# A change to a kernel

A Trainium2 kernel in raw Bass. Each change is traced through the code before it is run; then its result is given, and at the end why.

## The inputs

From the reference program:

~~~python
D_MODEL = 1024
BATCH = 1
SEQ = 512
DEPTH = 2
CHUNK = 64
Q_BLOCK = 128
N_MIXERS = 2
ATTN_HEADS = 8
ATTN_HEAD_DIM = 64
ATTN_WIDTH = ATTN_HEADS * 2 * ATTN_HEAD_DIM
ROPE_DIM = ATTN_HEAD_DIM // 4
ROPE_THETA = 500000.0
CONV_WIDTH = 3
CONV_CH = D_MODEL
D_FF = -(-8 * D_MODEL // (3 * 256)) * 256
ALPHA = (2 * DEPTH) ** 0.25
BETA = (8 * DEPTH) ** -0.25
N_ATTN_LAYERS = (DEPTH + 1) // 2
N_CONV_LAYERS = DEPTH // 2
LN_EPS = 1e-5
NEG_INF = -1e30
DEPTH_2 = 1
N_HEADS_ATTN = 8
N_KV_HEADS = 2
HEAD_DIM_ATTN = 64
ATTN_GROUP = N_HEADS_ATTN // N_KV_HEADS
WINDOW = 128
ATTN_BLOCK = WINDOW
N_REL_BUCKETS = 32
REL_MAX_DISTANCE = 128
N_HEADS_MLSTM = 4
HEAD_DIM_MLSTM = 128
MLSTM_CHUNK = 64
CONV_WIDTH_2 = 5
ATTN_Q_W = N_HEADS_ATTN * HEAD_DIM_ATTN
ATTN_KV_W = N_KV_HEADS * HEAD_DIM_ATTN
MLSTM_W = N_HEADS_MLSTM * HEAD_DIM_MLSTM
MLSTM_GATE_W = 2 * 2 * N_HEADS_MLSTM
MERGE_W = 2 * D_MODEL
D_IN_PROJ = sum(IN_SPLITS)
N_GROUPS = 4
EXPERTS_PER_GROUP = 8
TOP_K_EXPERT = 2
def setup_inputs(seed=0):
    out = dict(first_inputs(seed))
    for name, value in second_inputs(seed + 1).items():
        if name != "x":
            out[name + "_2"] = value
    return out
def setup_inputs(seed=0):
    import zlib
    import numpy as np
    out = dict(_drawn_inputs(seed))
    spreads = {}
    factors = {'attn_lambda_q2': 5.712,
     'attn_subln_g': 2.909,
     'norm1_g_2': 3.376,
     'attn_q_gain_2': 6.664,
     'attn_k_gain_2': 7.375,
     'attn_sink_2': 8.0,
     'mlstm_conv_b_2': 18.733,
     'mlstm_out_gain_2': 4.933,
     'merge_b_2': 7.072,
     'norm2_g_2': 2.704,
     'b_router_group_2': 3.343,
     'b_router_expert_2': 3.149}
    for name, (base, spread) in spreads.items():
        noise = np.random.default_rng([zlib.crc32(name.encode()), seed]).standard_normal(out[name].shape)
        drawn = base * np.exp(spread * noise) if base else spread * noise
        out[name] = __import__('jax').numpy.asarray(drawn.astype(out[name].dtype))
    for name, factor in factors.items():
        out[name] = (out[name] * factor).astype(out[name].dtype)
    return out
~~~

## The kernel

This version passes the check below. Parts that the changes do not touch are left out, as marked.

~~~python
import math
from contextlib import ExitStack, contextmanager
import numpy as np
import concourse.bass as bass
from concourse import mybir
F32 = mybir.dt.float32
F32R = mybir.dt.float32r
I32 = mybir.dt.int32
U32 = mybir.dt.uint32
ALU = mybir.AluOpType
ACT = mybir.ActivationFunctionType
AX_X = mybir.AxisListType.X
P = 128
SEQ = 512
TILES = SEQ // P
D = 1024
DC = D // P
BANKF = 512
# ... lines 19 to 23 left out
D_FF = 2816
FC = D_FF // P
ALPHA = 4.0 ** 0.25
LN_EPS = 1e-5
RMS_EPS = 1e-6
# ... lines 29 to 34 left out
BUCKETS = 32
# ... lines 36 to 56 left out
RING = 4
# ... lines 58 to 63 stand in the diff
        counts = (2, 2, 1, 2, 1) if n == 5 else (2, 2, 2, 2)
# ... lines 65 to 71 left out
class Count:
    def __init__(self, sem):
        self.sem, self.start, self.n, self.first = sem, 0, 0, 0
    def add(self, k=1):
        self.n += k
        return self.now
    @property
    def now(self):
        return self.start + self.n
    def mod(self, m):
        return (self.first + self.n) % m
# ... lines 83 to 86 left out
    first = {c: c.now for c in per}
# ... lines 88 to 94 left out
        c.start, c.n, c.first = first[c] + n * k, 0, first[c] + n * k
# ... lines 96 to 102 left out
def build(nc, A, out):
    ctx = ExitStack()
    with ctx:
        base = (nc.sbuf_base + 63) // 64 * 64
        at = [base]
        def place(name, shape, dt, where=at):
            size = int(np.prod(shape[1:])) * 4
            t = nc.alloc_sbuf_tensor_at(name, shape, dt, offset=where[0])
            where[0] += (size + 31) // 32 * 32
            return t
        def sem(name):
            return ctx.enter_context(nc.semaphore(name))
        wraw = place("wraw", [P, RING, 2, BANKF], F32)
        whi = place("whi", [P, RING, 2, BANKF], F32R)
        wlo = place("wlo", [P, RING, 2, BANKF], F32R)
# ... lines 118 to 129 stand in the diff
        arena = at[0]
        aa = [arena]
# ... lines 132 to 142 left out
        oss = place("oss", [P, U1], F32, aa)
        orstd = place("orstd", [P, U1], F32, aa)
# ... lines 145 to 158 stand in the diff
        v2 = place("v2", [P, TILES, KVW], F32, ad)
# ... lines 160 to 162 left out
        tail = ad[0]
# ... lines 164 to 188 left out
        uhi = place("uhi", [P, DC, SEQ], F32R, au)
        ulo = place("ulo", [P, DC, SEQ], F32R, au)
# ... lines 191 to 235 left out
        before = gb[:, 1, 384:512]
# ... lines 237 to 239 left out
        g3 = place("g3", [P, D], F32, [af[0]])
# ... lines 241 to 244 left out
        x2d = nc.dram_tensor("x2d", [SEQ, D], F32, kind="Internal").ap()
        ps = ctx.enter_context(nc.psum_tensor("ps", [P, 8, BANKF], F32))
        w_loaded = [sem(f"w_loaded{s}") for s in range(RING)]
        w_hi = sem("w_hi")
        w_lo = sem("w_lo")
        w_used = sem("w_used")
        acc_free = sem("acc_free")
        tile_full = sem("tile_full")
        ms_ready = sem("ms_ready")
        sd_ready = sem("sd_ready")
        xn_ready = sem("xn_ready")
        xt_full = sem("xt_full")
        xt_hi = sem("xt_hi")
        xt_lo = sem("xt_lo")
        const_in = sem("const_in")
        x_in = sem("x_in")
        gb_in = sem("gb_in")
# ... lines 262 to 265 left out
        rope_done = sem("rope_done")
# ... lines 267 to 281 left out
        ol_ready = sem("ol_ready")
        side_ready = sem("side_ready")
        k_hi = sem("k_hi")
        k_lo = sem("k_lo")
# ... lines 286 to 340 left out
        u_lo = sem("u_lo")
        x2_stored = [sem(f"x2_stored{n}") for n in range(2)]
# ... lines 343 to 376 left out
        wo = A["attn_w_o"][0].rearrange("(k p) n -> p k n", p=P)
        block = ctx.enter_context(nc.Block())
        @block.sync
        def _(sp):
# ... lines 381 to 388 left out
            def load(parts):
                j = pair[0]
                slot_free(j)
                for dst, src in parts(j % RING):
                    sp.dma_start(dst, src).then_inc(w_loaded[j % RING], 16)
                pair[0] += 1
            def moe_loads(sp):
                wx = A["l_expert"]
                sp.wait_ge(w_used, pair[0])
                def load_experts(ea, eb, i=None):
                    for s in range(SLOTS):
                        if i is not None:
                            sp.wait_ge(m_used, i * SLOTS + (s + 1))
                        src = wx[bass.ds(eb if s % 2 else ea, 1), s // 2, :, :].rearrange("e p n -> p (e n)")
# ... lines 403 to 409 stand in the diff
                def expert(n):
                    return sp.value_load(be[0:1, bass.ds(n, 1)], min_val=0, max_val=EXPERTS - 1)
                with sp.Fori(0, more) as i:
                    load_experts(expert(i * 2 + 2), expert(i * 2 + 3), i)
                sp.wait_ge(y_stored, more * 16 + 32)
                for t in range(TILES):
# ... lines 416 to 432 stand in the diff
                    for u in range(RING):
                        s = (j0 + u) % RING
                        sp.wait_ge(w_hi, g * RING + (j0 + u - RING + 1))
                        sp.wait_ge(w_lo, g * RING + (j0 + u - RING + 1))
# ... lines 437 to 439 left out
            def ffn_stream(layer):
                wg = A["ffn_w_gate"][layer].rearrange("(k p) n -> p k n", p=P)
                wu = A["ffn_w_up"][layer].rearrange("(k p) n -> p k n", p=P)
                wd = A["ffn_w_down"][layer].rearrange("(k p) n -> p k n", p=P)
# ... lines 444 to 455 stand in the diff
                for k in range(0, chunks, 2):
# ... lines 457 to 463 stand in the diff
            block_stream(w2, COL_K, 2 * KVW)
# ... lines 465 to 470 left out
            wbm = A["w_branch_mlstm_2"][0].rearrange("(k p) n -> p k n", p=P)
# ... lines 472 to 478 stand in the diff
        def _(act):
            loads = [Count(w_loaded[s]) for s in range(RING)]
            hi, step = Count(w_hi), Count(act_step)
# ... lines 482 to 521 stand in the diff
            act.dma_start(sinx[:, :, :, :], A["c_sin"]).then_inc(const_in, 16)
            for n, name in enumerate(("q1", "k1", "q2", "k2")):
                act.dma_start(lamv[:, n, :], A[f"attn_lambda_{name}"][0].partition_broadcast(P)).then_inc(const_in, 16)
            act.dma_start(gsub[:, 0:1], A["attn_subln_g"][0].rearrange("(e a) -> e a", a=1)).then_inc(const_in, 16)
            act.dma_start(gb[:, 0, :], A["ln1_g"][0].partition_broadcast(P)).then_inc(gb_in, 16)
# ... lines 527 to 538 left out
            act.wait_ge(lam_prod, 1)
# ... lines 540 to 545 stand in the diff
                    nk = (u // HEADS + 1) * P
# ... lines 547 to 549 left out
                    for c in range(2):
                        act.activation(prob[:, u % 2, c, 0:nk], ps[:, 2 * (u % 2) + c, 0:nk], ACT.Exp,
                                       bias=nmax[:, u % 2, c:c + 1],
# ... lines 553 to 560 left out
                if k >= 4:
# ... lines 562 to 564 left out
                    if u:
# ... lines 566 to 571 stand in the diff
                act.wait_ge(on_turned, b + 1)
# ... lines 573 to 580 stand in the diff
            free.add(6)
            def next_norm(g, b):
                act.dma_start(gb[:, 0, :], g.partition_broadcast(P)).then_inc(gb_in, 16)
                if b is not None:
                    act.dma_start(gb[:, 1, :], b.partition_broadcast(P)).then_inc(gb_in, 16)
            def product_groups(n, dmas, cols, take, keep, next_split):
                per = {c: RING for c in (hi, used)} | {c: 1 for c in (free, kh, side)}
                per |= {c: 16 * dmas for c in loads}
                def body(g, following):
# ... lines 590 to 596 left out
                    act.wait_ge(acc_free, free.add())
                    keep(g).then_inc(k_hi, 1)
# ... lines 599 to 617 stand in the diff
            product_groups(
# ... lines 619 to 632 stand in the diff
            act.dma_start(cut[:, :, :], A["c_cut"]).then_inc(vec_in, 16)
            n2s = Count(n2_sd)
            def root2(cols):
                act.wait_ge(n2_ms, n2s.now + 1)
# ... lines 637 to 724 left out
            for half in range(2):
                for _ in range(RING):
                    split()
                act.wait_ge(u_sum, half + 1)
                act.copy(uhi[:, 4 * half:4 * half + 4, :], mgs[:, 4 * half:4 * half + 4, :]).then_inc(u_hi, 1)
            for _ in range(RING):
                split()
# ... lines 732 to 738 stand in the diff
            more = act.value_load(be[0:1, UNITS:UNITS + 1], min_val=EXPERTS // 2 - 1, max_val=PAIRS - 1)
            def keep_tokens(n):
                act.wait_ge(xg_turned, n + 1)
                act.copy(mx[:, :, :].rearrange("p (b c) n -> p b (c n)", b=2), ps[:, 4:6, :]).then_inc(mx_ready, 1)
# ... lines 743 to 753 left out
# ... lines 754 to 779 stand in the diff
# ... lines 780 to 782 left out
            pool.tensor_tensor(gwlo[:, :, :, 0:4], g4, gwhi[:, :, :, 0:4].bitcast(F32), ALU.subtract).then_inc(gw_split, 1)
# ... lines 784 to 836 left out
        def _(dve):
            step = Count(dve_step)
            used, free, tfull = Count(w_used), Count(acc_free), Count(tile_full)
            ms, xn, xtlo = Count(ms_ready), Count(xn_ready), Count(xt_lo)
            gbs = Count(gb_in)
            def run(ins, count=step):
                ins.then_inc(count.sem, 1)
# ... lines 844 to 881 stand in the diff
# ... lines 882 to 958 left out
            def o_low(b):
                dve.wait_ge(oh_ready, b + 1)
                hiv = xhi[:, :, b * P:(b + 1) * P].rearrange("p (b c) n -> p b c n", b=2)
                lov = xlo[:, :, b * P:(b + 1) * P].rearrange("p (b c) n -> p b c n", b=2)
# ... lines 963 to 969 left out
# ... lines 970 to 976 stand in the diff
                    par = free.mod(2)
                    dve.wait_ge(w_used, used.add(RING))
# ... lines 979 to 981 left out
# ... lines 982 to 988 stand in the diff
                                                     ps[:, 4 * par + 2:4 * par + 4, :].rearrange("p b n -> p (b n)"), ALU.mult),
# ... lines 990 to 996 stand in the diff
            per_step = {step: 4}
# ... lines 998 to 1005 left out
            product_groups(
# ... lines 1007 to 1030 stand in the diff
            def head_norm(v, s, n, cols):
# ... lines 1032 to 1179 left out
            for half in range(2):
                ga_, gm_ = mgs[:, 4 * half:4 * half + 4, :], mgs[:, 8 + 4 * half:12 + 4 * half, :]
                for g in (ga_, gm_):
                    par = free.mod(2)
                    dve.wait_ge(w_used, used.add(2))
                    run(dve.tensor_tensor(g, g, ps[:, 4 * par:4 * par + 4, :], ALU.mult), free)
# ... lines 1186 to 1204 stand in the diff
            tok4 = lambda v, n: v.unsqueeze(1).to_broadcast([P, TILES, n])
# ... lines 1206 to 1317 left out
        def _(pe):
            pair = Count(w_used)
            xt = Count(xt_full)
            free, klo, xlow, xnr = Count(acc_free), Count(k_lo), Count(xt_lo), Count(xn_ready)
            def pair_ready(ahead=0):
                pe.wait_ge(w_lo, pair.now + 1 + ahead)
            def three(dst, ahi, alo, bhi, blo, start, stop):
                pe.matmul(dst, ahi, bhi, start=start, stop=False)
                pe.matmul(dst, ahi, blo, start=False, stop=False)
                return pe.matmul(dst, alo, bhi, start=False, stop=stop)
# ... lines 1328 to 1339 stand in the diff
                        for t in range(TILES):
                            tok = slice(t * P, (t + 1) * P)
# ... lines 1342 to 1345 left out
            def feature_group(banks, chunks=DC, first=0):
                par = free.mod(2)
                if free.first + free.n >= 2:
# ... lines 1349 to 1354 stand in the diff
                        for b in range(banks):
                            f = slice(b * P, (b + 1) * P)
                            mm = three(ps[:, 4 * par + b, :], whi[:, s, c, f], wlo[:, s, c, f],
                                       xhi[:, first + k, :], xlo[:, first + k, :], k == 0, k == chunks - 1)
# ... lines 1359 to 1402 stand in the diff
                               rows[0:BUCKETS + 1, 1, :], start=True, stop=True)
# ... lines 1404 to 1406 left out
            pe.wait_ge(const_in, 16 * 8)
# ... lines 1408 to 1414 stand in the diff
                token_group()
# ... lines 1416 to 1460 left out
            for b in range(TILES):
                pe.wait_ge(on_ready, b + 1)
# ... lines 1463 to 1479 stand in the diff
                token_group(cols)
# ... lines 1481 to 1610 left out
            pe.wait_ge(ym_lo, 1)
# ... lines 1612 to 1621 stand in the diff
                for k in range(DC):
# ... lines 1623 to 1696 left out
    half, exact = BUCKETS // 2, BUCKETS // 4
# ... lines 1698 to 1724 left out
        np.repeat(a.astype(np.float32).reshape(TILES, P, 1, HALF), 8, axis=2).transpose(1, 0, 2, 3))
# ... lines 1726 to 1741 left out
        for kind in range(2):
# ... lines 1743 to 1763 left out
    A = {name: nc.dram_tensor(name, a.shape, mybir.dt.from_np(a.dtype), kind="ExternalInput").ap()
         for name, a in arrays.items()}
# ... lines 1766 to 1769 left out
~~~

## The check

Each version is built for the chip and then run in the instruction-level simulator with its race detector on. The run must end, and the outputs must be finite and agree with the reference within bounds. A version can fail by a data race, a semaphore race, a deadlock, NaN or inf, wrong values, a read of memory that it has not written, or a refusal by the build. The simulator fills memory that was never written with NaN and refuses most reads of bytes that still belong to an earlier tile.

## Change 1, to the kernel above

~~~diff
--- before.py
+++ after.py
@@ -58,6 +58,7 @@
 U1 = TILES * HEADS
 PARTS = (5, 4, 5, 4, 5, 4, 5)
 KM, VM, OM, MG = 0, 1, 2, 3
+CONV_ORDER = (2, 3, 0, 1)
 def schedule():
     steps = []
     for g, n in enumerate(PARTS):
@@ -118,12 +119,14 @@
         xhi = place("xhi", [P, DC, SEQ], F32R)
         xlo = place("xlo", [P, DC, SEQ], F32R)
         hres = place("hres", [P, TILES, D], F32)
+        at_scr = at[0]
         scr = place("scr", [P, 2, D], F32)
         gb = place("gb", [P, 2, D], F32)
         ident = place("ident", [P, P], F32)
         stats = place("stats", [P, TILES, 2, 6], F32)
         mv = place("mv", [P, TILES, 2], F32)
         rstd = place("rstd", [P, TILES], F32)
+        epsc = place("epsc", [P, 2], F32)
         nmax = place("nmax", [P, 2, 2], F32)
         lsum = place("lsum", [P, 2, 2], F32)
         rsum = place("rsum", [P, 2, 2], F32)
@@ -145,14 +148,23 @@
         rl = place("rl", [P, U1, 2], F32, aa)
         ratio = place("ratio", [P, 2], F32, aa)
         gsub = place("gsub", [P, 2], F32, aa)
+        at_free = aa[0]
+        assert at_free + 8192 <= nc.sbuf_usable_end
         af = [arena]
         hhi = place("hhi", [P, FC, SEQ], F32R, af)
         hlo = place("hlo", [P, FC, SEQ], F32R, af)
+        down_hi = [hhi[:, 2 * i:2 * i + 2, :] for i in range(RING)]
+        down_lo = [hlo[:, 2 * i:2 * i + 2, :] for i in range(RING)]
+        wo_at = (at_scr, at_free, arena, arena + 8192)
+        wo_hi = [place(f"wo_hi{i}", [P, 2, BANKF], F32R, [wo_at[i]])[:, :, :] for i in range(RING)]
+        wo_lo = [place(f"wo_lo{i}", [P, 2, BANKF], F32R, [wo_at[i] + 4096])[:, :, :] for i in range(RING)]
         ac = [arena]
         yhi = place("yhi", [P, DC, SEQ], F32R, ac)
         ylo = place("ylo", [P, DC, SEQ], F32R, ac)
         upad = place("upad", [P, 2 + SEQ], F32, ac)
         cw = place("cw", [P, 3, DC], F32, ac)
+        cout_hi = [place(f"cout_hi{i}", [P, 2, BANKF], F32R, ac)[:, :, :] for i in range(RING)]
+        cout_lo = [place(f"cout_lo{i}", [P, 2, BANKF], F32R, ac)[:, :, :] for i in range(RING)]
         ad = [arena]
         q2T = place("q2T", [P, HEADS // 2, SEQ], F32, ad)
         k2T = place("k2T", [P, KVH, SEQ], F32, ad)
@@ -403,7 +415,7 @@
                         sp.dma_start(wexp[s][:, :], src).then_inc(m_loaded[s], 16)
                 load_experts(0, 1)
                 for t in range(TILES):
-                    sp.wait_ge(xn_ready, 16 + t + 1)
+                    sp.wait_ge(xn_ready, 32 + 2 * (t + 1))
                     sp.dma_start(x2d[t * P:(t + 1) * P, :], scr[:, t % 2, :]).then_inc(x2_stored[t % 2], 16)
                 sp.wait_ge(routed, 1)
                 more = sp.value_load(be[0:1, UNITS:UNITS + 1], min_val=EXPERTS // 2 - 1, max_val=PAIRS - 1)
@@ -416,17 +428,18 @@
                     for k in range(TOP):
                         sp.dma_start(wexp[2 * t + k][:, 0:D], y2d[k * SEQ + t * P:k * SEQ + (t + 1) * P, :]).then_inc(y_in[t], 16)
                 for t in range(TILES):
-                    sp.wait_ge(xn_ready, 20 + t + 1)
+                    sp.wait_ge(xn_ready, 40 + t + 1)
                     sp.dma_start(out[0, t * P:(t + 1) * P, :], hres[:, t, :]).then_inc(out_done, 16)
                 sp.wait_ge(out_done, 16 * TILES)
-            def rows_stream(w, chunks):
-                for k in range(0, chunks, 2):
-                    for half in range(2):
-                        load(lambda s: [(wraw[:, s, :, :], w[:, k:k + 2, half * BANKF:(half + 1) * BANKF])])
+            def rows_stream(w, chunks, tail, halves):
+                steps = [(k, half) for k in range(0, chunks - tail, 2) for half in range(2)]
+                steps += [(k, half) for half in halves for k in range(chunks - tail, chunks, 2)]
+                for k, half in steps:
+                    load(lambda s: [(wraw[:, s, :, :], w[:, k:k + 2, half * BANKF:(half + 1) * BANKF])])
             for g in range(6):
                 for k in range(0, DC, 2):
                     load(lambda s: [(wraw[:, s, :, :], wq[:, k:k + 2, g * BANKF:(g + 1) * BANKF])])
-            rows_stream(wo, DC)
+            rows_stream(wo, DC, DC, (0, 1))
             def looped(n, parts):
                 j0 = pair[0]
                 with sp.Fori(0, n) as g:
@@ -444,12 +457,12 @@
                 H = BANKF // 2
                 looped(FC // 2, lambda g, u, s: [(wraw[:, s, :, part * H:(part + 1) * H], w[:, 2 * u:2 * u + 2, bass.ds(g * H, H)])
                                                  for part, w in enumerate((wg, wu))])
-                rows_stream(wd, FC)
+                rows_stream(wd, FC, 2 * RING, (1, 0))
             ffn_stream(0)
             wc = A["conv_w_in"][0].rearrange("(k p) (three n) -> p k three n", p=P, three=3)
             looped(DC, lambda g, u, s: [(wraw[:, s, :, part * P:(part + 1) * P], wc[:, 2 * u:2 * u + 2, part, bass.ds(g * P, P)])
                                         for part in range(3)])
-            rows_stream(A["conv_w_out"][0].rearrange("(k p) n -> p k n", p=P), DC)
+            rows_stream(A["conv_w_out"][0].rearrange("(k p) n -> p k n", p=P), DC, DC, (1, 0))
             ffn_stream(1)
             w2 = A["w_in_2"][0].rearrange("(k p) n -> p k n", p=P)
             def block_stream(w, c0, cols, chunks=DC):
@@ -457,7 +470,7 @@
                     load(lambda s: [(wraw[:, s, :, 0:cols], w[:, k:k + 2, c0:c0 + cols])])
             block_stream(w2, COL_Q, QW)
             sp.wait_ge(rel_stored, 16)
-            sp.wait_ge(xn_ready, 16)
+            sp.wait_ge(xn_ready, 32)
             for h in range(HEADS):
                 src = relrows[h, P - 1:P - 1 + P * (NREL - 1)].rearrange("(q c) -> q c", c=NREL - 1)[:, 0:3 * P]
                 sp.dma_start(relb[:, h, :], src).then_inc(relb_in, 16)
@@ -472,7 +485,7 @@
             for half in range(2):
                 block_stream(wba, half * BANKF, BANKF, 4)
                 block_stream(wbm, half * BANKF, BANKF, 4)
-            rows_stream(A["w_out_2"][0].rearrange("(k p) n -> p k n", p=P), DC)
+            rows_stream(A["w_out_2"][0].rearrange("(k p) n -> p k n", p=P), DC, RING, (0, 1))
             moe_loads(sp)
             return
         @block.scalar
@@ -482,40 +495,36 @@
             used = Count(w_used)
             xthi = Count(xt_hi)
             sd = Count(sd_ready)
-            def split(cols=BANKF, dmas=1, slot=None):
+            def split(cols=BANKF, dmas=1, behind=RING, dst=None):
                 s = hi.mod(RING)
                 act.wait_ge(w_loaded[s], loads[s].add(16 * dmas))
-                if hi.first + hi.n >= RING:
-                    act.wait_ge(w_used, hi.now - (RING - 1))
-                act.copy(whi[:, s, :, 0:cols], wraw[:, s, :, 0:cols]).then_inc(w_hi, 1)
+                if dst is None and hi.first + hi.n >= RING:
+                    act.wait_ge(w_used, hi.now - (behind - 1))
+                act.copy(whi[:, s, :, 0:cols] if dst is None else dst, wraw[:, s, :, 0:cols]).then_inc(w_hi, 1)
                 hi.add()
             def xt_split(t):
-                act.wait_ge(xt_full, xthi.now + 1)
-                act.copy(xhi[:, :, t * P:(t + 1) * P].rearrange("p (b c) n -> p b c n", b=2),
-                         ps[:, 2 * t:2 * t + 2, :].rearrange("p b (c n) -> p b c n", c=4)).then_inc(xt_hi, 1)
-                xthi.add()
-            def roots(t):
-                t_ = t
-                act.wait_ge(ms_ready, sd.now + 1)
-                act.activation(rstd[:, t:t + 1], mv[:, t, 1:2], ACT.Sqrt).then_inc(sd_ready, 1)
-                sd.add()
-            def norm_tail(next_split, per_tile=1):
-                for _ in range(per_tile):
-                    roots(0)
-                for _ in range(per_tile):
-                    roots(1)
-                xt_split(0)
-                for _ in range(per_tile):
-                    roots(2)
-                xt_split(1)
-                for _ in range(per_tile):
-                    roots(3)
-                next_split()
-                next_split()
-                xt_split(2)
-                xt_split(3)
-                next_split()
-                next_split()
+                for b in range(2):
+                    act.wait_ge(xt_full, xthi.now + 1)
+                    act.copy(xhi[:, 4 * b:4 * b + 4, t * P:(t + 1) * P],
+                             ps[:, 2 * t + b, :].rearrange("p (c n) -> p c n", c=4)).then_inc(xt_hi, 1)
+                    xthi.add()
+            def roots(t, kinds):
+                for kind in kinds:
+                    act.wait_ge(ms_ready, sd.now + 1)
+                    act.activation(rstd[:, t:t + 1], mv[:, t, 1:2], ACT.Sqrt, bias=epsc[:, kind:kind + 1],
+                                   scale=1.0 if kind == 0 else 1.0 / D).then_inc(sd_ready, 1)
+                    sd.add()
+            def norm_tail(next_split, kinds=(0,), order=(0, 1, 2, 3)):
+                roots(order[0], kinds)
+                roots(order[1], kinds)
+                xt_split(order[0])
+                xt_split(order[1])
+                roots(order[2], kinds)
+                for _ in range(RING):
+                    next_split()
+                xt_split(order[2])
+                roots(order[3], kinds)
+                xt_split(order[3])
             act.dma_start(ident[:, :], A["c_ident"]).then_inc(const_in, 16)
             act.dma_start(hres[:, :, :], A["x"][0].rearrange("(t p) d -> p t d", p=P)).then_inc(x_in, 16)
             act.dma_start(cosx[:, :, :, :], A["c_cos"]).then_inc(const_in, 16)
@@ -540,6 +549,9 @@
             act.activation(lams[:, 2:4], lams[:, 0:2], ACT.Exp).then_inc(lam_exp, 1)
             for _ in range(RING):
                 split()
+            act.wait_ge(rope_done, 4)
+            split(dst=wo_hi[0])
+            split(dst=wo_hi[1])
             for k in range(U1 + 4):
                 if k < U1:
                     u = k
@@ -566,6 +578,8 @@
                         act.wait_ge(o_sq, u)
                     act.activation(osq[:, :], otok[:, b, h * P:(h + 1) * P], ACT.Square,
                                    accum_out=oss[:, u:u + 1]).then_inc(o_sq, 1)
+            split(dst=wo_hi[2])
+            split(dst=wo_hi[3])
             act.wait_ge(oms_ready, 1)
             act.activation(orstd[:, :], oss[:, :], ACT.Sqrt).then_inc(osd_ready, 1)
             for b in range(TILES):
@@ -573,8 +587,6 @@
                 act.activation(xhi[:, :, b * P:(b + 1) * P].rearrange("p (b c) n -> p b c n", b=2),
                                ps[:, 2 * b:2 * b + 2, :].rearrange("p b (c n) -> p b c n", c=4),
                                ACT.Identity, scale=gsub[:, 1:2]).then_inc(oh_ready, 1)
-            for _ in range(RING):
-                split()
             used.add(24 + 8)
             free, kh = Count(acc_free), Count(k_hi)
             side = Count(side_ready)
@@ -599,19 +611,25 @@
                     kh.add()
                 groups(act, n - 1, per, lambda g: body(g, lambda: split(cols=cols, dmas=dmas)))
                 body(n - 1, next_split)
-            def ffn(next_split, per_tile=1):
+            def ffn(next_split, kinds=(0,)):
                 product_groups(
                     FC // 2, 2, BANKF,
                     lambda par: act.activation(scr[:, 0, :], ps[:, 4 * par:4 * par + 2, :].rearrange("p b n -> p (b n)"), ACT.Silu),
                     lambda g: act.copy(hhi[:, bass.ds(g * 2, 2), :].rearrange("p c n -> p (c n)"), scr[:, 1, :]),
                     lambda: split())
-                for _ in range(FC - RING):
+                first = hi.now - RING
+                for _ in range(FC - 3 * RING):
                     split()
+                for i in range(RING):
+                    act.wait_ge(w_used, first + 2 * (i + 1))
+                    split(dst=down_hi[i])
+                for _ in range(RING):
+                    split(behind=2 * RING)
                 used.add(FC)
-                norm_tail(next_split, per_tile)
-            norm_tail(lambda: split(dmas=2))
+                norm_tail(next_split, kinds)
+            norm_tail(lambda: split(dmas=2, behind=2 * RING))
             next_norm(A["ln2_g"][0], A["ln2_b"][0])
-            ffn(lambda: split(cols=3 * P, dmas=3))
+            ffn(lambda: split(cols=3 * P, dmas=3, behind=2 * RING))
             next_norm(A["ln1_g"][1], A["ln1_b"][1])
             for k in range(3):
                 act.dma_start(cw[:, k, :], A["l_conv_w"][:, k, :]).then_inc(cw_in, 16)
@@ -619,14 +637,14 @@
                 DC, 3, 3 * P,
                 lambda par: act.copy(scr[:, 0, 0:SEQ], ps[:, 4 * par + 2, :]),
                 lambda g: act.copy(yhi[:, bass.ds(g, 1), :].rearrange("p c n -> p (c n)"), scr[:, 1, 0:SEQ]),
-                lambda: split())
-            for _ in range(DC - RING):
-                split()
+                lambda: split(dst=cout_hi[hi.n % RING]))
+            for _ in range(RING):
+                split(behind=2 * RING)
             used.add(DC)
-            norm_tail(lambda: split(dmas=2))
+            norm_tail(lambda: split(dmas=2, behind=2 * RING), order=CONV_ORDER)
             next_norm(A["ln2_g"][1], A["ln2_b"][1])
             act.dma_start(g3[:, :], A["norm1_g_2"][0].partition_broadcast(P)).then_inc(g3_in, 16)
-            ffn(lambda: split(), 2)
+            ffn(lambda: split(behind=2 * RING), (0, 1))
             act.dma_start(gb[:, 0, :], A["norm2_g_2"][0].partition_broadcast(P)).then_inc(gb_in, 16)
             act.dma_start(gwraw[:, :, :], A["w_in_2"][0].rearrange("(k p) n -> p k n", p=P)[:, :, COL_GATE:COL_MG]).then_inc(gw_in, 16)
             act.dma_start(vecs[:, :], A["l_vecs"]).then_inc(vec_in, 16)
@@ -732,7 +750,7 @@
             act.dma_start(rwraw[:, :, :], A["l_router"].rearrange("(k p) n -> p k n", p=P)).then_inc(route_in, 16)
             act.dma_start(gb[:, 1, 256:648], A["c_route"]).then_inc(route_in, 16)
             act.dma_start(rbias, A["l_router_b"].partition_broadcast(P)).then_inc(route_in, 16)
-            norm_tail(lambda: None)
+            norm_tail(lambda: None, (1,))
             act.wait_ge(e_arg, 1)
             act.activation(earg[:, :, :], earg[:, :, :], ACT.Exp).then_inc(e_exp, 1)
             act.wait_ge(routed, 1)
@@ -754,26 +772,35 @@
         @block.gpsimd
         def _(pool):
             lo = Count(w_lo)
-            def split(cols=BANKF, slot=None):
+            def split(cols=BANKF, dst=None):
                 s = lo.mod(RING)
                 pool.wait_ge(w_hi, lo.now + 1)
-                pool.tensor_tensor(wlo[:, s, :, 0:cols], wraw[:, s, :, 0:cols],
-                                   whi[:, s, :, 0:cols].bitcast(F32), ALU.subtract).then_inc(w_lo, 1)
+                h, l = dst or (whi[:, s, :, 0:cols], wlo[:, s, :, 0:cols])
+                pool.tensor_tensor(l, wraw[:, s, :, 0:cols], h.bitcast(F32), ALU.subtract).then_inc(w_lo, 1)
                 lo.add()
+            def extra_splits(his, los):
+                for dst in zip(his, los):
+                    split(dst=dst)
             def splits(n, cols=BANKF):
                 with turns(pool, n // RING, {lo: RING}):
                     for _ in range(RING):
                         split(cols)
                 for _ in range(n % RING):
                     split(cols)
-            splits(6 * 4 + 8)
-            splits(FC // 2 * 4 + FC)
+            splits(6 * 4 + 4)
+            extra_splits(wo_hi, wo_lo)
+            splits(FC // 2 * 4 + FC - 2 * RING)
+            extra_splits(down_hi, down_lo)
+            splits(RING)
             splits(DC * 4, 3 * P)
-            splits(8)
-            splits(FC // 2 * 4 + FC)
+            extra_splits(cout_hi, cout_lo)
+            splits(RING)
+            splits(FC // 2 * 4 + FC - 2 * RING)
+            extra_splits(down_hi, down_lo)
+            splits(RING)
             splits(4)
             pool.wait_ge(gw_in, 16)
-            pool.wait_ge(xn_ready, 4 * 4)
+            pool.wait_ge(xn_ready, 4 * 8)
             pool.memset(gwhi[:, :, :, :].bitcast(F32), 0.0).then_inc(pool_step, 1)
             pool.memset(gwlo[:, :, :, :].bitcast(F32), 0.0).then_inc(pool_step, 1)
             pool.wait_ge(pool_step, 2)
@@ -844,38 +871,47 @@
                 dve.wait_ge(count.sem, count.add())
             relk = Count(rel_kept)
             def xt_low(t):
-                dve.wait_ge(xt_hi, xtlo.now + 1)
-                hiv = xhi[:, :, t * P:(t + 1) * P].rearrange("p (b c) n -> p b c n", b=2)
-                lov = xlo[:, :, t * P:(t + 1) * P].rearrange("p (b c) n -> p b c n", b=2)
-                run(dve.tensor_tensor(lov, ps[:, 2 * t:2 * t + 2, :].rearrange("p b (c n) -> p b c n", c=4),
-                                      hiv.bitcast(F32), ALU.subtract), xtlo)
-            def layer_norm_tile(t, alpha, chunks, last=None):
-                if t < TILES - 1:
-                    dve.wait_ge(tile_full, tfull.add())
-                else:
-                    dve.wait_ge(w_used, used.add(chunks))
+                for b in range(2):
+                    dve.wait_ge(xt_hi, xtlo.now + 1)
+                    hiv, lov = (x[:, 4 * b:4 * b + 4, t * P:(t + 1) * P] for x in (xhi, xlo))
+                    run(dve.tensor_tensor(lov, ps[:, 2 * t + b, :].rearrange("p (c n) -> p c n", c=4),
+                                          hiv.bitcast(F32), ALU.subtract), xtlo)
+            def ln_half(t, a):
+                h = hres[:, t, a * BANKF:(a + 1) * BANKF]
+                run(dve.scalar_tensor_tensor(h, h, ALPHA, ps[:, 2 * t + a, :], ALU.mult, ALU.add))
+                run(dve.bn_stats(stats[:, t, a, :], h))
+            def ln_rest(t, last=None):
                 h = hres[:, t, :]
-                run(dve.scalar_tensor_tensor(h.rearrange("p (a n) -> p a n", a=2), h.rearrange("p (a n) -> p a n", a=2),
-                                             alpha, ps[:, 2 * t:2 * t + 2, :], ALU.mult, ALU.add))
-                for a in range(2):
-                    run(dve.bn_stats(stats[:, t, a, :], h[:, a * BANKF:(a + 1) * BANKF]))
-                run(dve.bn_aggr(mv[:, t, :], stats[:, t, :, :].rearrange("p a s -> p (a s)")))
-                run(dve.tensor_scalar(mv[:, t, 1:2], mv[:, t, 1:2], LN_EPS, None, ALU.add), ms)
+                run(dve.bn_aggr(mv[:, t, :], stats[:, t, :, :].rearrange("p a s -> p (a s)")), ms)
+                if gb_due[0]:
+                    dve.wait_ge(gb_in, gbs.add(gb_due[0]))
+                    gb_due[0] = 0
+                run(dve.scalar_tensor_tensor(h, h, mv[:, t, 0:1], gb[:, 0, :], ALU.subtract, ALU.mult))
                 dve.wait_ge(sd_ready, ms.now)
                 run(dve.reciprocal(rstd[:, t:t + 1], rstd[:, t:t + 1]))
-                if t == 0:
-                    dve.wait_ge(gb_in, gbs.add(32))
-                run(dve.scalar_tensor_tensor(h, h, mv[:, t, 0:1], gb[:, 0, :], ALU.subtract, ALU.mult))
-                run(dve.scalar_tensor_tensor(h, h, rstd[:, t:t + 1], gb[:, 1, :], ALU.mult, ALU.add), last or xn)
-            def norm_stage(tile):
-                tile(0)
-                tile(1)
-                xt_low(0)
-                tile(2)
-                xt_low(1)
-                tile(3)
-                xt_low(2)
-                xt_low(3)
+                for a in range(2):
+                    c = slice(a * BANKF, (a + 1) * BANKF)
+                    run(dve.scalar_tensor_tensor(h[:, c], h[:, c], rstd[:, t:t + 1], gb[:, 1, c], ALU.mult, ALU.add), last or xn)
+            def norm_stage(chunks, half, rest, tail=2 * RING, order=(0, 1, 2, 3)):
+                end = used.add(chunks)
+                for n, t in enumerate(order[:3]):
+                    dve.wait_ge(tile_full, tfull.add())
+                    half(t, 0)
+                    half(t, 1)
+                    rest(t)
+                    if n:
+                        xt_low(order[n - 1])
+                t = order[3]
+                dve.wait_ge(w_used, end - tail // 2)
+                half(t, 0)
+                xt_low(order[2])
+                dve.wait_ge(w_used, end)
+                half(t, 1)
+                rest(t)
+                xt_low(t)
+            gb_due = [32]
+            run(dve.memset(epsc[:, 0:1], LN_EPS))
+            run(dve.memset(epsc[:, 1:2], RMS_EPS))
             for half in range(2):
                 dve.wait_ge(rel_full, half + 1)
                 run(dve.tensor_copy(relkept[:, 4 * half:4 * half + 4, :], ps[:, 4 * half:4 * half + 4, :]), relk)
@@ -970,7 +1006,7 @@
             scale_o(3)
             o_low(2)
             o_low(3)
-            norm_stage(lambda t: layer_norm_tile(t, ALPHA, DC))
+            norm_stage(DC, ln_half, ln_rest)
             side, kh, kl = Count(side_ready), Count(k_hi), Count(k_lo)
             def product_groups(n, make, low):
                 def body(g):
@@ -982,7 +1018,7 @@
                     run(low(g), kl)
                 groups(dve, n, {used: RING, side: 1, kh: 1, free: 1, kl: 1} | per_step, body)
             per_step = {}
-            def ffn(tile=None):
+            def ffn(rest=ln_rest):
                 product_groups(
                     FC // 2,
                     lambda g, par: dve.tensor_tensor(scr[:, 1, :], scr[:, 0, :],
@@ -990,7 +1026,8 @@
                     lambda g: dve.tensor_tensor(hlo[:, bass.ds(g * 2, 2), :].rearrange("p c n -> p (c n)"), scr[:, 1, :],
                                                 hhi[:, bass.ds(g * 2, 2), :].rearrange("p c n -> p (c n)").bitcast(F32),
                                                 ALU.subtract))
-                norm_stage(tile or (lambda t: layer_norm_tile(t, ALPHA, FC)))
+                gb_due[0] = 32
+                norm_stage(FC, ln_half, rest)
             ffn()
             run(dve.memset(upad[:, 0:2], 0.0))
             dve.wait_ge(cw_in, 48)
@@ -1007,24 +1044,24 @@
                 DC, gated,
                 lambda g: dve.tensor_tensor(ylo[:, bass.ds(g, 1), :].rearrange("p c n -> p (c n)"), scr[:, 1, 0:SEQ],
                                             yhi[:, bass.ds(g, 1), :].rearrange("p c n -> p (c n)").bitcast(F32), ALU.subtract))
-            norm_stage(lambda t: layer_norm_tile(t, ALPHA, DC))
+            gb_due[0] = 32
+            norm_stage(DC, ln_half, ln_rest, order=CONV_ORDER)
             per_step = {}
-            xf = Count(xt_full)
-            xf.add(16)
-            def rms_tile(t, gain, base):
+            def rms_scale(t, gain):
                 h, x = hres[:, t, :], scr[:, t % 2, :]
-                if t >= 2:
-                    dve.wait_ge(xt_full, base + t - 1)
-                run(dve.tensor_tensor_reduce(x, h, h, 1.0, 0.0, ALU.mult, ALU.add, mv[:, t, 0:1]))
-                run(dve.tensor_scalar(mv[:, t, 1:2], mv[:, t, 0:1], 1.0 / D, RMS_EPS, ALU.mult, ALU.add), ms)
                 dve.wait_ge(sd_ready, ms.now)
                 run(dve.reciprocal(rstd[:, t:t + 1], rstd[:, t:t + 1]))
-                run(dve.scalar_tensor_tensor(x, h, rstd[:, t:t + 1], gain, ALU.mult, ALU.mult), xn)
+                for a in range(2):
+                    c = slice(a * BANKF, (a + 1) * BANKF)
+                    run(dve.scalar_tensor_tensor(x[:, c], h[:, c], rstd[:, t:t + 1], gain[:, c], ALU.mult, ALU.mult), xn)
             def both_norms(t):
-                layer_norm_tile(t, ALPHA, FC, last=step)
+                ln_rest(t, last=step)
                 if t == 0:
                     dve.wait_ge(g3_in, 16)
-                rms_tile(t, g3[:, :], 16)
+                if t >= 2:
+                    dve.wait_ge(xt_full, 32 + 2 * (t - 1))
+                run(dve.tensor_tensor_reduce(scr[:, t % 2, :], hres[:, t, :], hres[:, t, :], 1.0, 0.0, ALU.mult, ALU.add, mv[:, t, 1:2]), ms)
+                rms_scale(t, g3[:, :])
             ffn(both_norms)
             dve.wait_ge(vec_in, 32)
             n2m, n2d = Count(n2_ms), Count(n2_done)
@@ -1186,19 +1223,22 @@
                 run(dve.tensor_tensor(ga_, ga_, gm_, ALU.add), us)
                 dve.wait_ge(u_hi, half + 1)
                 run(dve.tensor_tensor(ulo[:, 4 * half:4 * half + 4, :], ga_, uhi[:, 4 * half:4 * half + 4, :].bitcast(F32), ALU.subtract), ul)
-            def add_tile(t):
-                if t < TILES - 1:
-                    dve.wait_ge(tile_full, tfull.add())
+            def add_half(t, a):
+                c = slice(a * BANKF, (a + 1) * BANKF)
+                h, x = hres[:, t, c], scr[:, t % 2, c]
+                run(dve.tensor_tensor(h, h, ps[:, 2 * t + a, :], ALU.add))
+                if t >= 2 and a == 0:
+                    dve.wait_ge(xt_full, 40 + 2 * (t - 1))
+                    dve.wait_ge(x2_stored[t % 2], 16)
+                if a == 0:
+                    run(dve.tensor_tensor_reduce(x, h, h, 1.0, 0.0, ALU.mult, ALU.add, mv[:, t, 0:1]))
                 else:
-                    dve.wait_ge(w_used, used.add(DC))
-                h = hres[:, t, :].rearrange("p (a n) -> p a n", a=2)
-                run(dve.tensor_tensor(h, h, ps[:, 2 * t:2 * t + 2, :], ALU.add))
+                    run(dve.tensor_tensor_reduce(x, h, h, 1.0, mv[:, t, 0:1], ALU.mult, ALU.add, mv[:, t, 1:2]), ms)
+            def add_rest(t):
                 if t == 0:
                     dve.wait_ge(gb_in, gbs.add(16))
-                if t >= 2:
-                    dve.wait_ge(x2_stored[t % 2], 16)
-                rms_tile(t, gb[:, 0, :], 20)
-            norm_stage(add_tile)
+                rms_scale(t, gb[:, 0, :])
+            norm_stage(DC, add_half, add_rest, tail=RING)
             dve.wait_ge(route_in, 48)
             dve.wait_ge(logits_full, 1)
             lg = ps[:, 0, 0:TILES * ROUTE].rearrange("p (t n) -> p t n", n=ROUTE)
@@ -1328,12 +1368,23 @@
             def turn(t, src):
                 for c in range(DC):
                     mm = pe.transpose(ps[:, 2 * t + c // 4, (c % 4) * P:(c % 4 + 1) * P], src[:, c * P:(c + 1) * P], ident[:, :])
-                mm.then_inc(xt_full, 1)
-                xt.add()
+                    if c % 4 == 3:
+                        mm.then_inc(xt_full, 1)
+                        xt.add()
+            def turn_normed(t, source=None):
+                src = source(t) if source else hres[:, t, :]
+                for b in range(2):
+                    pe.wait_ge(xn_ready, xnr.add())
+                    for c in range(4 * b, 4 * b + 4):
+                        mm = pe.transpose(ps[:, 2 * t + b, (c % 4) * P:(c % 4 + 1) * P], src[:, c * P:(c + 1) * P], ident[:, :])
+                    mm.then_inc(xt_full, 1)
+                    xt.add()
             def token_group(cols=BANKF, chunks=DC):
                 par = free.mod(2)
                 for u in range(chunks // 2):
                     pair_ready()
+                    if u == 2:
+                        pe.wait_ge(xt_lo, xlow.now)
                     s = pair.mod(RING)
                     for c in range(2):
                         k = 2 * u + c
@@ -1349,6 +1400,8 @@
                     pe.wait_ge(acc_free, free.now - 1)
                 for u in range(chunks // 2):
                     pair_ready()
+                    if u == 2:
+                        pe.wait_ge(xt_lo, xlow.now)
                     s = pair.mod(RING)
                     for c in range(2):
                         k = 2 * u + c
@@ -1359,44 +1412,66 @@
                     mm.then_inc(w_used, 1)
                     pair.add()
                 free.add()
-            def turn_normed(source=None):
-                for t in range(TILES):
-                    pe.wait_ge(xn_ready, xnr.add())
-                    turn(t, source(t) if source else hres[:, t, :])
-                pe.wait_ge(xt_lo, xlow.add(TILES))
-            def ffn(source=None):
+            def ffn(source=None, middle=RING):
                 groups(pe, FC // 2, {pair: RING, free: 1}, lambda g: feature_group(4))
-                pe.wait_ge(acc_free, free.now)
-                pe.wait_ge(k_lo, klo.add(FC // 2))
-                row_sums(hhi, hlo, FC)
-                turn_normed(source)
-            def row_sums(ahi, alo, chunks):
-                steps = [(k, half) for k in range(0, chunks, 2) for half in range(2)]
-                body, last = steps[:-RING], steps[-RING:]
-                for n, (k0, half) in enumerate(body):
-                    pair_ready()
-                    s = pair.mod(RING)
+                base = klo.now
+                row_sums(hhi, hlo, FC, list(zip(down_hi, down_lo)), source, middle=middle,
+                         ready=lambda k, t: pe.wait_ge(k_lo, base + k // 2 + 1))
+                klo.add(FC // 2)
+            def row_sums(ahi, alo, chunks, extra, source=None, ready=None, halves=(1, 0), order=(0, 1, 2, 3), middle=RING):
+                tail = RING + len(extra)
+                def products(t, half, k0, bhi, blo):
                     for c in range(2):
-                        for t in range(TILES):
-                            tok = slice(t * P, (t + 1) * P)
-                            mm = three(ps[:, 2 * t + half, :], ahi[:, k0 + c, tok], alo[:, k0 + c, tok],
-                                       whi[:, s, c, :], wlo[:, s, c, :], k0 + c == 0, False)
-                    mm.then_inc(w_used, 1)
-                    pair.add()
-                for t in range(TILES):
-                    tok = slice(t * P, (t + 1) * P)
-                    for n, (k0, half) in enumerate(last):
-                        if t == 0:
+                        tok = slice(t * P, (t + 1) * P)
+                        mm = three(ps[:, 2 * t + half, :], ahi[:, k0 + c, tok], alo[:, k0 + c, tok],
+                                   bhi[:, c, :], blo[:, c, :], k0 + c == 0, k0 + c == chunks - 1)
+                    return mm
+                ring = lambda n: (whi[:, (pair.mod(RING) + n) % RING, :, :], wlo[:, (pair.mod(RING) + n) % RING, :, :])
+                pe.wait_ge(acc_free, free.now - 1)
+                late = (free.first + free.n - 1) % 2
+                if chunks > tail:
+                    for tiles in ((2 - 2 * late, 3 - 2 * late), (2 * late, 2 * late + 1)):
+                        for n in range(2):
                             pair_ready(n)
-                        s = (pair.mod(RING) + n) % RING if t < 3 else pair.mod(RING)
-                        for c in range(2):
-                            mm = three(ps[:, 2 * t + half, :], ahi[:, k0 + c, tok], alo[:, k0 + c, tok],
-                                       whi[:, s, c, :], wlo[:, s, c, :], k0 + c == 0, k0 + c == chunks - 1)
-                        if t == TILES - 1:
+                            if tiles[0] == 2 * late:
+                                pe.wait_ge(acc_free, free.now)
+                            for t in tiles:
+                                ready(0, t)
+                                mm = products(t, n, 0, *ring(n))
+                            if tiles[0] == 2 * late:
+                                mm.then_inc(w_used, 1)
+                    pair.add(2)
+                    for k0 in range(2, chunks - tail, 2):
+                        for half in range(2):
+                            pair_ready()
+                            ready(k0, 0)
+                            for t in range(TILES):
+                                mm = products(t, half, k0, *ring(0))
                             mm.then_inc(w_used, 1)
                             pair.add()
-                    if t < TILES - 1:
+                ks = range(chunks - tail, chunks, 2)
+                steps = [(half, k0) for half in halves for k0 in ks]
+                kept = list(extra) + [ring(len(extra) + n) for n in range(RING)] if halves[0] == 1 else [ring(n) for n in range(RING)] + list(extra)
+                steps = [(n, half, k0, kept[n]) for n, (half, k0) in enumerate(steps)]
+                for p, t in enumerate(order):
+                    pe.wait_ge(acc_free, free.now - (1 if chunks <= tail and t // 2 != late else 0))
+                    mine = steps if p < 3 else sorted(steps, key=lambda a: (a[1], a[0]))
+                    for m, (n, half, k0, (bhi, blo)) in enumerate(mine):
+                        if p == 0:
+                            pair_ready(n)
+                        ready(k0, t)
+                        mm = products(t, half, k0, bhi, blo)
+                        if p == 3:
+                            mm.then_inc(w_used, 1)
+                            if m == middle - 1:
+                                turn_normed(order[2], source)
+                    if p < 3:
                         mm.then_inc(tile_full, 1)
+                    if p in (1, 2):
+                        turn_normed(order[p - 1], source)
+                pair.add(tail)
+                turn_normed(order[3], source)
+                pe.wait_ge(xt_lo, xlow.add(2 * TILES) - 1)
             pe.wait_ge(rel_in, 32)
             for h in range(HEADS):
                 mm = pe.matmul(ps[:, h, :], rows[0:BUCKETS + 1, 0, h:h + 1].to_broadcast([BUCKETS + 1, P]),
@@ -1408,7 +1483,7 @@
             pe.wait_ge(x_in, 16)
             for t in range(TILES):
                 turn(t, hres[:, t, :])
-            pe.wait_ge(xt_lo, xlow.add(TILES))
+            pe.wait_ge(xt_lo, xlow.add(2 * TILES))
             for g in range(6):
                 if g >= 2:
                     pe.wait_ge(acc_free, g - 1)
@@ -1463,17 +1538,16 @@
                 for h in range(HEADS):
                     mm = pe.transpose(ps[:, 2 * b + h // 4, (h % 4) * P:(h % 4 + 1) * P], otok[:, b, h * P:(h + 1) * P], ident[:, :])
                 mm.then_inc(on_turned, 1)
-            pe.wait_ge(ol_ready, TILES)
-            row_sums(xhi, xlo, DC)
-            turn_normed()
+            pe.wait_ge(acc_free, free.now)
+            row_sums(xhi, xlo, DC, list(zip(wo_hi, wo_lo)), halves=(0, 1), ready=lambda k, t: pe.wait_ge(ol_ready, t + 1))
             ffn()
             groups(pe, DC, {pair: RING, free: 1}, lambda g: feature_group(3))
-            pe.wait_ge(acc_free, free.now)
-            pe.wait_ge(k_lo, klo.add(DC))
-            row_sums(yhi, ylo, DC)
-            turn_normed()
+            base = klo.now
+            row_sums(yhi, ylo, DC, list(zip(cout_hi, cout_lo)), order=CONV_ORDER,
+                     ready=lambda k, t: pe.wait_ge(k_lo, base + k + 2))
+            klo.add(DC)
             normed = lambda t: scr[:, t % 2, :]
-            ffn(normed)
+            ffn(normed, middle=6)
             def token_cols(cols):
                 if free.first + free.n >= 2:
                     pe.wait_ge(acc_free, free.now - 1)
@@ -1612,10 +1686,9 @@
             for half in range(2):
                 for branch in range(2):
                     feature_group(4, 4, 4 * branch)
-            pe.wait_ge(acc_free, free.now)
-            pe.wait_ge(u_lo, 2)
-            row_sums(uhi, ulo, DC)
-            turn_normed(normed)
+            row_sums(uhi, ulo, DC, [], normed, halves=(0, 1), middle=2,
+                     ready=lambda k, t: pe.wait_ge(u_lo, k // 4 + 1))
+            pe.wait_ge(xt_lo, xlow.now)
             pe.wait_ge(rw_split, 1)
             for t in range(TILES):
                 tok = slice(t * P, (t + 1) * P)
~~~

### Trace

1. The diff, hunk by hunk.
- `CONV_ORDER=(2,3,0,1)`; `epsc` adds 32 bytes.
- `wo_hi/lo` alias scr, the space after `aa`, and 16 KiB at the arena. `down_hi/lo` alias hhi/hlo chunks 0..7. `cout_hi/lo` follow cw.
- SP: xn_ready constants change and `rows_stream` gets a tail order.
- ACT: `split` gains `dst` and `behind`; xt_split works by bank; roots take bias and scale.
- Pool: extra splits.
- DVE: norms by half, with `gb_due`.
- PE: half-tile turns, late xt_lo waits, new `row_sums`.

2. Space. `ac` holds yhi 16384 + ylo 16384 + upad 2056 (padded 2080) + cw 96 + cout 32768 = 67712 bytes. hhi+hlo take 90112, so it fits. wo_hi[0] and wo_lo[0] take 4096+4096 = 8192, exactly scr. The `at_free` piece is asserted.

3. Do the FFN streams agree? SP: k=0..12 in both halves is 14 steps, then half 1 with k=14..20, then half 0: 22. PE: 2 for k0=0, 12 for k0=2..12, tail 8: 22. ACT: 4 from the last group, 10, 4 into down, 4 into the ring: 22. Pool: 44+14, 4, 4. All agree.

4. Is down_hi overwritten too early? ACT waits `w_used >= first + 2*(i+1)`. For i=0 that is both halves of k0=0. The first block increments only in its second tile group, so all four tiles have read chunks 0 and 1. For i=3, first+8 closes k0=6. Tail products read chunks 14..21 only. Pool writes down_lo after w_hi, behind the same wait. Closed.

5. Ring reuse. Step 18 writes the whi slot of step 10; `behind=8` waits for w_used 11, so step 10 is consumed. Step 22 rewrites step 18's slot and waits for 15. In pass p=3 the sort by half puts half 0 first. With halves (1,0), half 0 is n=4..7, the ring entries, so the 15th increment is step 18's last read. Steps 23..25 follow with 16..18. For wo, halves (0,1) put ring entries first; step 32 waits for 25 and slot 0 is free. For conv, S+4 waits S-3 and releases S-4; S+8 waits S+1, the first ring entry under (1,0). `hi.n % RING` starts at 0 after a loop resets n, giving cout 0,1,2,3. Closed.

6. Can the pipeline lock? PE turns order[0] after p=1, order[1] after p=2, and order[2] after `middle` steps of p=3. ACT does roots 0 and 1, xt_split 0 and 1, roots 2, then four splits. Those need only the first four p=3 increments, which precede turns at middle 4 or 6. DVE finishes rest(order[2]) before waiting on p=3, so PE's xn wait is met. DVE's xt_low(order[2]) needs xt_hi after that turn; ACT reaches it before roots(order[3]). With middle=2 the splits are no-ops. No cycle.

7. PSUM. `half(t,0)` reads bank 2t after `end - tail//2`: four of eight steps, or two of four for w_out, exactly half 0 by the sort. PE then writes bank 2t+1. The Trainium skill's PSUM page asks for guarding by bank, which this does. Transposes into 2t+b follow xn_ready, after both halves were read.

8. acc_free parity. Before conv-out, free is 6+11+8=25, so late=0 and tiles 2,3 may start at free.now-1; tiles 0,1 wait for free.now. CONV_ORDER matches. In the FFNs the first block picks tiles of the other parity first. For wo the full wait comes before the call, and ol_ready t+1 guards each tile's turned banks.

9. Next-phase reads. PE leaves at xlow minus 1. The only missing piece is chunks 4..7 of the last tile, since DVE does b=0 first. `u == 2` starts chunk 4 and waits for xlow.now, in both token_group and feature_group. The router section has its own full wait. Closed.

10. Absolute counts. xn: 8 each for wo, ffn, conv, ffn2 gives 32, since the inner layer norm counts on step; w_out gives 40. SP's 32, 32+2(t+1), 40+t+1 and pool's 32 agree. xt_full: the initial turn 8, then 16, 24, 32; base 32 in both_norms and 40 in add_half. For t=2 the wait is 34 or 42, tile 0 fully turned, before scr[0] is overwritten; x2_stored is also awaited.

11. Readiness. FFN k0 needs k_lo base+k0/2+1, the group holding chunks k0 and k0+1. Conv needs base+k+2, one chunk per group. w_out needs u_lo 1 for chunks 0..3 and 2 for 4..7. All right.

12. Values. ACT computes sqrt(var+LN_EPS) for kind 0 and sqrt(sum/D+RMS_EPS) for kind 1. epsc is written on DVE before any ms_ready. In both_norms, mv[1] is overwritten only after sd_ready shows the first root was read. add_half chains the second sum from mv[:,t,0:1] as the starting value, a [P,1] SBUF operand with fp32 dtype. Scalar pointers are legal for the engine; whether the builder accepts one there cannot be seen.

13. gb: gb_due is 32 before each layer norm, add 16 for the last, matching the DMAs. ACT reloads gb only after the last tile's xt_full, which follows DVE's final gb read.

14. Aliases of wo. scr is overwritten after `rope_done` 4; the rope code is left out. The later Silu write to scr follows PE's row_sums. wo_hi[2..3] are written after the last o square on ACT, which follows the last attention products. Which tensors sit in the arena's first 16 KiB (lines 132-142) is left out; if otok lay there, the turns would read garbage. No printed line shows that. Cout lies over hhi chunks 17 upward and part of hlo, whose FFN readers finished before ACT left norm_tail.

15. Weighing. No printed line gives a fault. The riskiest new access is ACT's write of down_hi into live hhi, closed by `act.wait_ge(w_used, first + 2 * (i + 1))`. What remains is the unseen arena order under wo_hi[2..3], the rope use of scr, and the chained reduce operand. The forecast is a pass.

Verdict before the run: it passes the check (chance of passing: 77 in 100).

### Result

The version deadlocked.

~~~text
DeadlockException: Deadlock detected!
simulate(): machine quiescent with 55 timeline(s) still parked — deadlock:
  core 0 I-11690: parked on SemWait { wait: SyncWait { sync_type: semaphore, id: 111, ant_name: Some("xn_ready"), wait_mode: sem_ge_imm, wait_value: Some(37), wait_reg: None }, receive_overhead_ns: 29 }
  core 0 I-1171
~~~

## Trying a fix

The message, cut after its first parked line, shows a wait for `xn_ready` 37. After 32 counts, w_out's tiles 0 and 1 give 36, so 37 is tile 2's first half. With `middle=2`, PE asks for it in `turn_normed(order[2], source)` with two of its four last `w_used` increments unissued. DVE cannot supply it: `add_half(2, 0)` waits for `x2_stored[0]` 16. SP stores x2d only after `sp.wait_ge(w_used, pair[0])`, which needs those increments. The early turn set off this cycle. A repair must store tiles 0 and 1 before that wait, while expert loads stay behind it. Raising `middle` to 4 would also break the cycle but give up the early turn. The FFN and conv norms wait for no store.

~~~diff
--- before.py
+++ after.py
@@ -407,5 +407,4 @@
             def moe_loads(sp):
                 wx = A["l_expert"]
-                sp.wait_ge(w_used, pair[0])
                 def load_experts(ea, eb, i=None):
                     for s in range(SLOTS):
@@ -414,6 +413,8 @@
                         src = wx[bass.ds(eb if s % 2 else ea, 1), s // 2, :, :].rearrange("e p n -> p (e n)")
                         sp.dma_start(wexp[s][:, :], src).then_inc(m_loaded[s], 16)
-                load_experts(0, 1)
                 for t in range(TILES):
+                    if t == 2:
+                        sp.wait_ge(w_used, pair[0])
+                        load_experts(0, 1)
                     sp.wait_ge(xn_ready, 32 + 2 * (t + 1))
                     sp.dma_start(x2d[t * P:(t + 1) * P, :], scr[:, t % 2, :]).then_inc(x2_stored[t % 2], 16)
~~~

SP stores tiles 0 and 1 at `xn_ready` 34 and 36, which need nothing from the last `w_used` steps. Both stores satisfy the DVE waits for tiles 2 and 3, so PE receives 37 and finishes the products. Expert loads still follow the full count, and no semaphore total or address changes. A later race or wrong value that the deadlock hid, likely in the expert section, is the remaining risk; the cycle itself is plainly closed. Chance of passing: 86 in 100.

The patched version passed the check.

The pass confirms that storing tiles 0 and 1 before SP's full `w_used` wait ends the deadlock; the patched version was not run on a chip. The patch cures the fault and keeps the early turn. The words "must store tiles 0 and 1 before that wait" are too strict. Only tile 0's store has to precede it: PE's waits for tile 2 need `x2_stored[0]` alone, and DVE needs `x2_stored[1]` only for tile 3, for which PE waits after all its `w_used` increments are issued. The expert loads give up nothing: `xn_ready` 36 already precedes the last `w_used` increments, since PE passes 37 first. Raising `middle`, the other place named in the cause, was not run.

## Why change 1 failed

The rule is in the code: each queue meets its waits in order, so a store stands behind every wait written before it on SP. Before the change `turn_normed` followed all the products, and `w_used` was complete before PE waited for any tile. The Trainium skill's page on debugging hangs lists unsatisfiable semaphore waits as a cause. A chip would hang too (not run).

The trace in hindsight. Step 6 went wrong: "DVE finishes rest(order[2]) before waiting on p=3, so PE's xn wait is met" and "No cycle." It followed PE, ACT and DVE but left SP out, and did not ask what DVE's tile 2 needs beyond `tile_full`.

Step 10 met the missing edge, "x2_stored is also awaited", and took it only as protection for scr. It checked the constants 32+2(t+1) but never asked whether SP could reach that wait.

The printed `sp.wait_ge(w_used, pair[0])` at the head of `moe_loads`, set beside `if m == middle - 1:` in `row_sums`, would have shown it.

Step 15's "No printed line gives a fault" is therefore false, and its ranking left out the wait that failed. The message shows nothing against the counts in steps 3, 5 and 10, and the aliases in step 14 stand unchanged in the patched version, which passed.

To carry over. When a change moves a wait ahead of increments that used to precede it, list every queue that waits for any of those increments, DMA queues included. Then check that nothing issued behind such a wait feeds the moved one, directly or through another queue.
